# A change to a kernel

A Trainium2 kernel in Tile. Each change is traced through the code before it is run; then its result is given, and at the end why.

## The inputs

From the reference program:

~~~python
D_MODEL = 1024
BATCH = 1
SEQ = 1024
DEPTH = 2
N_MIXERS = 2
N_HEADS = 8
QK_HEAD_DIM = 128
V_HEAD_DIM = 128
KV_RANK = 256
IDX_HEADS = 8
IDX_HEAD_DIM = 64
TOPK_MAX = 256
Q_BLOCK = 128
A_IN = N_HEADS * QK_HEAD_DIM + KV_RANK + IDX_HEADS * IDX_HEAD_DIM + IDX_HEAD_DIM + IDX_HEADS
GMLP_HALF = 2 * D_MODEL
GMLP_GROUPS = 8
GMLP_GROUP_DIM = GMLP_HALF // GMLP_GROUPS
CHUNK = 128
D_FF = -(-8 * D_MODEL // (3 * 256)) * 256
N_MOD = 6
EPS = 1e-6
N_A = (DEPTH + 1) // 2
N_B = DEPTH // 2
kernel_name = 'hybrid_dsa_gmlp_swiglu_adaln'
_drawn_inputs = setup_inputs
def setup_inputs(seed: int = 0) -> dict:
    key = jax.random.key(seed)
    ks = jax.random.split(key, 24)
    f32 = jnp.float32
    nrm = lambda k, shape, s: jax.random.normal(k, shape, f32) * s
    D = D_MODEL
    return {
        'x': nrm(ks[0], (BATCH, SEQ, D), 1.0),
        'c': nrm(ks[1], (BATCH, D), 1.0),
        'mod_w': nrm(ks[2], (DEPTH, D, N_MOD * D), 0.5 * D ** -0.5),
        'mod_b': nrm(ks[3], (DEPTH, N_MOD * D), 0.02),
        'norm_mix_g': 1.0 + nrm(ks[4], (DEPTH, D), 0.02),
        'norm_ffn_g': 1.0 + nrm(ks[5], (DEPTH, D), 0.02),
        'a_w_in': nrm(ks[6], (N_A, D, A_IN), D ** -0.5),
        'a_g_kv': 1.0 + nrm(ks[7], (N_A, KV_RANK), 0.02),
        'a_g_kidx': 1.0 + nrm(ks[8], (N_A, IDX_HEAD_DIM), 0.02),
        'a_b_kidx': nrm(ks[9], (N_A, IDX_HEAD_DIM), 0.02),
        'a_w_uk': nrm(ks[10], (N_A, N_HEADS, QK_HEAD_DIM, KV_RANK), QK_HEAD_DIM ** -0.5),
        'a_w_uv': nrm(ks[11], (N_A, N_HEADS, KV_RANK, V_HEAD_DIM), KV_RANK ** -0.5),
        'a_w_o': nrm(ks[12], (N_A, N_HEADS * V_HEAD_DIM, D), (N_HEADS * V_HEAD_DIM) ** -0.5),
        'b_w_in': nrm(ks[13], (N_B, D, 2 * GMLP_HALF), D ** -0.5),
        'b_ln_g': 1.0 + nrm(ks[14], (N_B, GMLP_HALF), 0.02),
        'b_ln_b': nrm(ks[15], (N_B, GMLP_HALF), 0.02),
        'b_w_s': nrm(ks[16], (N_B, GMLP_GROUPS, CHUNK, CHUNK), 0.5 * CHUNK ** -0.5),
        'b_b_s': 1.0 + nrm(ks[17], (N_B, GMLP_GROUPS, CHUNK), 0.1),
        'b_w_out': nrm(ks[18], (N_B, GMLP_HALF, D), GMLP_HALF ** -0.5),
        'ffn_w_gate': nrm(ks[19], (DEPTH, D, D_FF), D ** -0.5),
        'ffn_w_up': nrm(ks[20], (DEPTH, D, D_FF), D ** -0.5),
        'ffn_w_down': nrm(ks[21], (DEPTH, D_FF, D), D_FF ** -0.5),
        'final_g': 1.0 + nrm(ks[22], (D,), 0.02),
    }
def setup_inputs(seed=0):
    import zlib
    import numpy as np
    out = dict(_drawn_inputs(seed))
    spreads = {}
    factors = {'norm_mix_g': 6.774,
     'norm_ffn_g': 6.822,
     'a_g_kv': 8.0,
     'a_g_kidx': 8.0,
     'a_b_kidx': 8.0,
     'b_ln_g': 47.854,
     'b_ln_b': 47.556,
     'final_g': 8.227,
     'b_b_s': 3.395}
    for name, (base, spread) in spreads.items():
        noise = np.random.default_rng([zlib.crc32(name.encode()), seed]).standard_normal(out[name].shape)
        drawn = base * np.exp(spread * noise) if base else spread * noise
        out[name] = __import__('jax').numpy.asarray(drawn.astype(out[name].dtype))
    for name, factor in factors.items():
        out[name] = (out[name] * factor).astype(out[name].dtype)
    return out
~~~

## The kernel

This version passes the check below.

~~~python
from contextlib import ExitStack
import concourse.bass as bass
import concourse.tile as tile
from concourse import mybir
from concourse.masks import make_identity
from concourse._compat import with_exitstack
F32 = mybir.dt.float32
F32R = mybir.dt.float32r
BF16 = mybir.dt.bfloat16
I32 = mybir.dt.int32
I16 = mybir.dt.int16
AF = mybir.ActivationFunctionType
ALU = mybir.AluOpType
PSUM = bass.MemoryType.PSUM
DRAM = bass.MemoryType.DRAM
P = 128
D = 1024
T = 1024
KT = 8
CW = 512
NH = 8
NB = 8
TOPK = 256
FT = 22
GE = 16
EPS = 1e-6
NEG = -3.0e38
ATT_SCALE = 128 ** -0.5
IDX_SCALE = (8 ** -0.5) * (64 ** -0.5)
VSTEP = (1, 2)
V_MODB, V_NMIX, V_NFFN, V_FIN, V_GKV, V_LNG, V_LNB, V_N = 0, 96, 112, 128, 136, 138, 154, 170
@with_exitstack
def trunk(ctx, tc, xT, c, modT, vec, kgb, w_idx, w_a, wuk, wuv, wo, wg, wu, wd,
          bwu, bwv, bwo, bws, bbs, outT):
    nc = tc.nc
    PE, DVE, ACT, POOL, SP = nc.tensor, nc.vector, nc.scalar, nc.gpsimd, nc.sync
    cst = ctx.enter_context(tc.tile_pool(name="cst", bufs=1))
    pg = ctx.enter_context(tc.tile_pool(name="pg", bufs=37))
    wrp = ctx.enter_context(tc.tile_pool(name="wrp", bufs=2))
    wsp = ctx.enter_context(tc.tile_pool(name="wsp", bufs=8))
    tmp = ctx.enter_context(tc.tile_pool(name="tmp", bufs=4))
    sm = ctx.enter_context(tc.tile_pool(name="sm", bufs=4))
    psa = ctx.enter_context(tc.tile_pool(name="psa", bufs=4, space=PSUM))
    psb = ctx.enter_context(tc.tile_pool(name="psb", bufs=4, space=PSUM))
    drm = ctx.enter_context(tc.tile_pool(name="drm", bufs=1, space=DRAM))
    def page(name, dt=F32):
        return pg.tile([P, 1024], dt, name=name, tag="pg")
    def t2(name, dt=F32):
        return tmp.tile([P, CW], dt, name=name, tag="t2")
    def pa(name):
        return psa.tile([P, CW], F32, name=name, tag="pa")
    def pb(name):
        return psb.tile([P, CW], F32, name=name, tag="pb")
    def hl(name):
        t = pg.tile([P, 2, CW], F32R, name=name, tag="pg")
        return t[:, 0, :], t[:, 1, :]
    def f(ap):
        return ap.bitcast(F32)
    def split_w(src, n, name, pool=None, eng=None, rpool=None):
        pl_, tag = pool or (wsp, "ws")
        rp, rtag = rpool or (wrp, "wr")
        r = rp.tile([P, 1024], F32, name=name + "r", tag=rtag)
        SP.dma_start(r[:, :n], src)
        h = pl_.tile([P, 1024], F32R, name=name + "h", tag=tag)
        l = pl_.tile([P, 1024], F32R, name=name + "l", tag=tag)
        ACT.copy(h[:, :n], r[:, :n])
        (eng or DVE).tensor_sub(l[:, :n], r[:, :n], f(h[:, :n]))
        return h, l
    def kslices(hl, n, w=P):
        h, l = hl
        return [(h[:, k * w:(k + 1) * w], l[:, k * w:(k + 1) * w]) for k in range(n)]
    def mm3(ps, st, mv, first, last):
        sh, sl = st
        mh, ml = mv
        PE.matmul(ps, sh, mh, start=first, stop=False)
        PE.matmul(ps, sh, ml, start=False, stop=False)
        PE.matmul(ps, sl, mh, start=False, stop=last)
    def acc_mm(ps, sts, mvs):
        n = len(sts)
        for i in range(n):
            mm3(ps, sts[i], mvs[i], i == 0, i == n - 1)
    def evac(ps, hi, lo):
        ACT.copy(hi, ps)
        DVE.tensor_sub(lo, ps, f(hi))
    ident = cst.tile([P, P], F32, name="ident")
    make_identity(nc, ident)
    ones = cst.tile([P, P], F32, name="ones")
    DVE.memset(ones, 1.0)
    V = cst.tile([P, V_N], F32, name="V")
    SP.dma_start(V, vec)
    cb = page("cb")
    SP.dma_start(cb, c.to_broadcast([P, D]))
    cact = page("cact")
    ACT.activation(cact, cb, AF.Silu)
    modv = [cst.tile([P, 48], F32, name=f"modv{l}") for l in range(2)]
    asc = [[cst.tile([P, KT], F32, name=f"asc{l}{s}") for s in range(2)] for l in range(2)]
    def mod_dot(l, j, m=None):
        if m is None:
            m = wrp.tile([P, 1024], F32, name="md", tag="wr")
        SP.dma_start(m, modT[l, j])
        dot = sm.tile([P, 1], F32, name="dot")
        DVE.scalar_tensor_tensor(m, m, 1.0, cact, op0=ALU.mult, op1=ALU.mult, accum_out=dot)
        DVE.tensor_add(modv[l][:, j:j + 1], dot, V[:, V_MODB + 48 * l + j:V_MODB + 48 * l + j + 1])
    def mod_a(l, s, k):
        gcol = (V_NFFN if s else V_NMIX) + 8 * l + k
        j = 24 * s + 8 + k
        DVE.scalar_tensor_tensor(asc[l][s][:, k:k + 1], modv[l][:, j:j + 1], 1.0, V[:, gcol:gcol + 1],
                                 op0=ALU.add, op1=ALU.mult)
    def rsqrt_small(v, n):
        s = sm.tile([P, 8], F32, name="rs_s")
        ACT.activation(s[:, :n], v, AF.Sqrt)
        y0 = sm.tile([P, 8], F32, name="rs_y0")
        DVE.reciprocal(y0[:, :n], s[:, :n])
        t = sm.tile([P, 8], F32, name="rs_t")
        DVE.tensor_mul(t[:, :n], y0[:, :n], y0[:, :n])
        DVE.scalar_tensor_tensor(t[:, :n], t[:, :n], -0.5, v, op0=ALU.mult, op1=ALU.mult)
        y = sm.tile([P, 8], F32, name="rs_y")
        DVE.scalar_tensor_tensor(y[:, :n], t[:, :n], 1.5, y0[:, :n], op0=ALU.add, op1=ALU.mult)
        return y
    def rstd_bcast(xs, n_feat, acc=None, sqs=None):
        st = pb("st")
        if acc is None:
            acc = tmp.tile([P, CW], F32, name="acc", tag="acc", bufs=1)
        for k, x in enumerate(xs):
            if k == 0:
                ACT.activation(acc, x, AF.Square)
            else:
                sq = sqs[k] if sqs else t2("sq")
                ACT.activation(sq, x, AF.Square)
                DVE.tensor_add(acc, acc, sq)
        v = sm.tile([P, 8], F32, name="var")
        for b in range(4):
            PE.matmul(st[:, b:b + 1], acc[:, b * P:(b + 1) * P], ones[:, 0:1], start=True, stop=True)
        DVE.tensor_scalar(v[:, :4], st[:, :4], 1.0 / n_feat, EPS, op0=ALU.mult, op1=ALU.add)
        y = rsqrt_small(v[:, :4], 4)
        dg = t2("dg")
        DVE.tensor_mul(dg.rearrange("p (b t) -> p b t", b=4), ident[:, None, :].to_broadcast([P, 4, P]),
                       y[:, :4, None].to_broadcast([P, 4, P]))
        rb = pb("rb")
        PE.matmul(rb, ones, dg, start=True, stop=True)
        return rb
    def norm_k(x, rb, a, sh, k):
        xr = t2("xr")
        DVE.tensor_mul(xr, x, rb)
        h = t2("hf")
        ACT.activation(h, xr, AF.Identity, scale=a[:, k:k + 1], bias=sh[:, k:k + 1])
        hi, lo = hl("h")
        ACT.copy(hi, h)
        (POOL if k % 2 else DVE).tensor_sub(lo, h, f(hi))
        return hi, lo
    def norm_chunk(xp, ch, a, sh):
        cs = slice(ch * CW, ch * CW + CW)
        rb = rstd_bcast([x[:, cs] for x in xp], D)
        return [norm_k(xp[k][:, cs], rb, a, sh, k) for k in range(KT)]
    x0 = [page("x0") for _ in range(KT)]
    for ch in range(2):
        for k in range(KT):
            SP.dma_start(x0[k][:, ch * CW:(ch + 1) * CW], xT[k, :, ch * CW:(ch + 1) * CW])
    rbs = page("rbs")
    acc0 = page("acc0")
    sq0 = [page("sq0") for _ in range(KT)]
    for ch in range(2):
        cs = slice(ch * CW, ch * CW + CW)
        ACT.copy(rbs[:, cs], rstd_bcast([x[:, cs] for x in x0], D, acc0[:, cs], [t[:, cs] for t in sq0]))
    def mod_first(k):
        mod_dot(0, 8 + k, page("md"))
        mod_dot(0, k, page("md"))
        mod_a(0, 0, k)
    mod_first(0)
    wis = kslices(split_w(w_idx, 8 * 72, "wi", pool=(pg, "pg"), rpool=(pg, "pg")), KT, 72)
    wqi = [kslices(split_w(w_a[10 + i], 1024, "wqi", eng=POOL, rpool=(pg, "pg")), KT) for i in range(4)]
    h0 = [[], []]
    kwp = [psa.tile([P, CW], F32, name="kw_ps", tag="pa") for _ in range(2)]
    qip = {(0, 0): pa("qi_ps"), (1, 0): pa("qi_ps")}
    for i in range(4):
        qip[i, 1] = pb("qi_ps")
    Q0 = 256
    def q_in(hlk, ch):
        return [t[:, Q0:] for t in hlk] if ch == 0 else hlk
    for k in range(KT):
        for ch in range(2):
            cs = slice(ch * CW, ch * CW + CW)
            h0[ch].append(norm_k(x0[k][:, cs], rbs[:, cs], asc[0][0], modv[0][:, 0:8], k))
        if k + 1 < KT:
            mod_first(k + 1)
        for ch in range(2):
            mm3(kwp[ch][:72], wis[k], h0[ch][k], k == 0, k == KT - 1)
        for (i, ch), p in qip.items():
            n = CW if ch else CW - Q0
            mm3(p[:, :n], wqi[i][k], q_in(h0[ch][k], ch), k == 0, k == KT - 1)
    kw = page("kw")
    for ch in range(2):
        DVE.tensor_copy(kw[:72, ch * CW:(ch + 1) * CW], kwp[ch][:72])
    qiA = [page("qiA", F32R) for _ in range(2)]
    qiB = [page("qiB", F32R) for _ in range(4)]
    def q_slot(h, ch):
        if ch == 0:
            return qiA[h // 4][:, (h % 4) * 256:(h % 4 + 1) * 256]
        return qiB[h // 2][:, (h % 2) * CW:(h % 2 + 1) * CW]
    def q_out(i, ch, p):
        n = CW if ch else CW - Q0
        q0, q1 = q_slot(2 * i, ch), q_slot(2 * i + 1, ch)
        ACT.copy(q0[0:64], p[0:64, :n])
        DVE.tensor_sub(q0[64:128], p[0:64, :n], f(q0[0:64]))
        ACT.copy(q1[64:128], p[64:128, :n])
        DVE.tensor_sub(q1[0:64], p[64:128, :n], f(q1[64:128]))
    for (i, ch), p in qip.items():
        q_out(i, ch, p)
    for i in range(2, 4):
        p = pa("qi_ps")
        acc_mm(p[:, :CW - Q0], wqi[i], [q_in(a, 0) for a in h0[0]])
        q_out(i, 0, p)
    wc = [kslices(split_w(w_a[8 + i], 1024, "wc", eng=POOL), KT) for i in range(2)]
    knat = page("knat")
    kn = knat[:, :NB * 72].rearrange("p (b d) -> p b d", b=NB)
    for ch in range(2):
        p = pb("kn_ps")
        for b in range(4):
            PE.transpose(p[:, b * 72:(b + 1) * 72], kw[:72, (ch * 4 + b) * P:(ch * 4 + b + 1) * P], ident[:72, :72])
        DVE.tensor_copy(knat[:, ch * 288:(ch + 1) * 288], p[:, :288])
    gb = cst.tile([P, 2, 64], F32, name="gb")
    SP.dma_start(gb, kgb.to_broadcast([P, 128]).rearrange("p (a d) -> p a d", a=2))
    mv = cst.tile([P, NB, 2], F32, name="mv")
    for b in range(NB):
        st6 = sm.tile([P, 6], F32, name="st6")
        DVE.bn_stats(st6, kn[:, b, 0:64])
        DVE.bn_aggr(mv[:, b, :], st6)
    kv_ = sm.tile([P, NB], F32, name="kvar")
    DVE.tensor_scalar(kv_, mv[:, :, 1], EPS, None, op0=ALU.add)
    kr = rsqrt_small(kv_, NB)
    kdup = page("kdup")
    kd = kdup.rearrange("p (b u d) -> p b u d", b=NB, u=2)
    for b in range(NB):
        DVE.tensor_scalar(kd[:, b, 0, :], kn[:, b, 0:64], mv[:, b, 0:1], kr[:, b:b + 1],
                          op0=ALU.subtract, op1=ALU.mult)
    DVE.tensor_mul(kd[:, :, 0, :], kd[:, :, 0, :], gb[:, 0:1, :].to_broadcast([P, NB, 64]))
    DVE.tensor_add(kd[:, :, 1, :], kd[:, :, 0, :], gb[:, 1:2, :].to_broadcast([P, NB, 64]))
    DVE.tensor_copy(kd[:, :, 0, :], kd[:, :, 1, :])
    aw = cst.tile([P, NB, 8], F32, name="aw")
    sg = cst.tile([P, NB, 8], F32, name="sg")
    DVE.tensor_scalar(sg, kn[:, :, 64:72], 0.0, 2.0, op0=ALU.is_ge, op1=ALU.mult)
    DVE.tensor_scalar(sg, sg, -1.0, None, op0=ALU.add)
    DVE.scalar_tensor_tensor(aw, kn[:, :, 64:72], IDX_SCALE, sg, op0=ALU.mult, op1=ALU.mult)
    kiH, kiL = page("kiH", F32R), page("kiL", F32R)
    for ch in range(2):
        p = pb("kT_ps")
        for b in range(4):
            PE.transpose(p[:, b * P:(b + 1) * P], kdup[:, (ch * 4 + b) * P:(ch * 4 + b + 1) * P], ident)
        evac(p, kiH[:, ch * CW:(ch + 1) * CW], kiL[:, ch * CW:(ch + 1) * CW])
    ckv = [(page("ch", F32R), page("cl", F32R)) for _ in range(2)]
    def ckv_chunk(ch):
        cs = slice(ch * CW, ch * CW + CW)
        craw = page("cr").rearrange("p (a t) -> p a t", a=2)
        for i in range(2):
            p = pb("c_ps")
            acc_mm(p, wc[i], h0[ch])
            ACT.copy(craw[:, i, :], p)
        rb = rstd_bcast([craw[:, i, :] for i in range(2)], 256)
        for i in range(2):
            cr = craw[:, i, :]
            DVE.scalar_tensor_tensor(cr, cr, V[:, V_GKV + i:V_GKV + i + 1], rb, op0=ALU.mult, op1=ALU.mult)
            ACT.copy(ckv[i][0][:, cs], cr)
            POOL.tensor_sub(ckv[i][1][:, cs], cr, f(ckv[i][0][:, cs]))
    ckv_chunk(0)
    blocks = list(range(2, NB))
    ng = len(blocks)
    groups = ((0, 1), (2, 3), (4, 5))
    sc, bias = {}, {}
    p24 = page("sc")
    sc[2], sc[4] = p24[:, :384], p24[:, 384:1024]
    for qb in (3, 5):
        sc[qb] = page("sc")[:, :(qb + 1) * P]
    for qb in (6, 7):
        sc[qb] = wsp.tile([P, 1024], F32, name="scw", tag="ws")[:, :(qb + 1) * P]
    for qbs in ((3, 2, 1, 0), (5, 4), (7, 6)):
        t = pg.tile([P, 2048], BF16, name="bias", tag="pg")
        o = 0
        for qb in qbs:
            bias[qb] = t[:, o:o + (qb + 1) * P]
            o += (qb + 1) * P
    for qb in range(2):
        n = (qb + 1) * P
        POOL.memset(bias[qb], 0.0)
        dgn = bias[qb][:, qb * P:n]
        POOL.affine_select(out=dgn, in_=dgn, compare_op=ALU.is_ge, fill=NEG, base=0,
                           pattern=[[-1, P]], channel_multiplier=1)
    def idx_scores(qb):
        n = (qb + 1) * P
        s_ = sc[qb]
        for s0 in range(0, n, CW):
            w = min(CW, n - s0)
            for h in range(8):
                p = pa("lg_ps")
                c0 = (qb - 4) * P if qb >= 4 else (qb - 2) * P
                q = q_slot(h, qb // 4)[:, c0:c0 + P]
                PE.matmul(p[:, :w], q, kiH[:, s0:s0 + w], start=True, stop=False)
                PE.matmul(p[:, :w], q, kiL[:, s0:s0 + w], start=False, stop=True)
                r = p
                ACT.activation(r[:, :w], p[:, :w], AF.Relu, scale=aw[:, qb, h:h + 1])
                if h == 0:
                    DVE.tensor_scalar(s_[:, s0:s0 + w], r[:, :w], sg[:, qb, 0:1], None, op0=ALU.mult)
                else:
                    DVE.scalar_tensor_tensor(s_[:, s0:s0 + w], r[:, :w], sg[:, qb, h:h + 1], s_[:, s0:s0 + w],
                                             op0=ALU.mult, op1=ALU.add)
        dgn = s_[:, qb * P:n]
        POOL.affine_select(out=dgn, in_=dgn, compare_op=ALU.is_ge, fill=NEG, base=0,
                           pattern=[[-1, P]], channel_multiplier=1)
    er = pg.tile([P, 2, 1024], BF16, name="er", tag="pg")
    cnt = cst.tile([P, ng], F32, name="cnt")
    sgn = cst.tile([P, ng], F32, name="sgn")
    nth = cst.tile([P, ng], F32, name="nth")
    cand = cst.tile([P, ng], I32, name="cand")
    rej = cst.tile([P, ng], I32, name="rej")
    need = cst.tile([P, ng], F32, name="need")
    lim = cst.tile([P, ng], F32, name="lim")
    for i, qb in enumerate(blocks):
        POOL.memset(lim[:, i:i + 1], float(2 * TOPK - (qb + 1) * P))
    def count_ge(i, th):
        DVE.tensor_scalar(bias[blocks[i]], sc[blocks[i]], th, None, op0=ALU.is_ge, op1=ALU.add,
                          accum_out=cnt[:, i:i + 1])
    def topk_high(g):
        gs = slice(g[0], g[-1] + 1)
        for i in g:
            count_ge(i, 0.0)
        DVE.tensor_scalar(cand[:, gs], cnt[:, gs], float(TOPK), -1.0, op0=ALU.is_lt, op1=ALU.mult)
        DVE.tensor_scalar(cand[:, gs], cand[:, gs], 1 << 30, None, op0=ALU.bitwise_xor)
        for bit in range(30, 15, -1):
            DVE.tensor_scalar(nth[:, gs], f(cand[:, gs]), -0.999999, -2.0 ** -125, op0=ALU.mult, op1=ALU.add)
            for i in g:
                hw = sc[blocks[i]].bitcast(BF16).rearrange("p (n u) -> p n u", u=2)[:, :, 1]
                ACT.activation(bias[blocks[i]], hw, AF.Sign, bias=nth[:, i:i + 1], scale=1.0,
                               accum_out=sgn[:, i:i + 1])
            DVE.tensor_tensor(rej[:, gs], sgn[:, gs], lim[:, gs], op=ALU.is_lt)
            DVE.tensor_scalar(rej[:, gs], rej[:, gs], float(1 << bit), None, op0=ALU.mult)
            DVE.scalar_tensor_tensor(cand[:, gs], rej[:, gs], 1 << (bit - 1), cand[:, gs],
                                     op0=ALU.bitwise_xor, op1=ALU.bitwise_xor)
    def topk_low(g):
        gs = slice(g[0], g[-1] + 1)
        for bit in range(15, -1, -1):
            for i in g:
                count_ge(i, f(cand[:, i:i + 1]))
            DVE.tensor_scalar(rej[:, gs], cnt[:, gs], float(TOPK), float(1 << bit), op0=ALU.is_lt, op1=ALU.mult)
            DVE.scalar_tensor_tensor(cand[:, gs], rej[:, gs], (1 << bit) >> 1, cand[:, gs],
                                     op0=ALU.bitwise_xor, op1=ALU.bitwise_xor)
        for i in g:
            qb = blocks[i]
            n = (qb + 1) * P
            th = f(cand[:, i:i + 1])
            e, rk = er[:, 0, :n], er[:, 1, :n].bitcast(I16)
            DVE.tensor_scalar(bias[qb], sc[qb], th, None, op0=ALU.is_gt, op1=ALU.add, accum_out=cnt[:, i:i + 1])
            DVE.tensor_scalar(need[:, i:i + 1], cnt[:, i:i + 1], -1.0, float(TOPK), op0=ALU.mult, op1=ALU.add)
            DVE.tensor_scalar(e, sc[qb], th, None, op0=ALU.is_equal)
            DVE.tensor_tensor_scan(rk, e, e, 0.0, op0=ALU.add, op1=ALU.bypass)
            DVE.scalar_tensor_tensor(e, rk, need[:, i:i + 1], e, op0=ALU.is_le, op1=ALU.mult)
            DVE.scalar_tensor_tensor(bias[qb], bias[qb], -1.0, e, op0=ALU.add, op1=ALU.add)
            ACT.activation(bias[qb], bias[qb], AF.Copy, scale=-NEG)
    q_d = drm.tile([NH, P, T], F32, name="q_d")
    o_d = drm.tile([NH, P, CW], F32, name="o_d")
    WQ = {}
    def q_load(h):
        if h < NH:
            WQ[h] = kslices(split_w(w_a[h], 1024, "wq", eng=POOL), KT)
    def q_proj(h):
        w = WQ[h]
        q = wsp.tile([P, 1024], F32, name="qT", tag="ws")
        for ch in range(2):
            p = pb("q_ps")
            acc_mm(p, w, h0[ch])
            ACT.copy(q[:, ch * CW:(ch + 1) * CW], p)
        SP.dma_start(q_d[h], q)
        q_load(h + 1)
    mod_q = [(0, j) for j in range(16, 48)] + [(1, j) for j in range(48)]
    def filler(n=3, pages=False):
        for _ in range(n):
            if mod_q:
                mod_dot(*mod_q.pop(0), page("md") if pages else None)
    q_load(0)
    for i in groups[0]:
        idx_scores(blocks[i])
    for i in groups[2]:
        idx_scores(blocks[i])
    ckv_chunk(1)
    for h in range(0, 1):
        q_proj(h)
    for i in groups[1]:
        idx_scores(blocks[i])
    for h in range(1, 8):
        q_proj(h)
    topk_high(groups[0])
    topk_high(groups[2])
    topk_low(groups[0])
    topk_high(groups[1])
    topk_low(groups[2])
    topk_low(groups[1])
    def split_pg(src, n, name):
        r = wrp.tile([P, 1024], F32, name=name + "r", tag="wr")
        SP.dma_start(r[:, :n], src)
        h, l = hl(name)
        ACT.copy(h[:, :n], r[:, :n])
        POOL.tensor_sub(l[:, :n], r[:, :n], f(h[:, :n]))
        return h, l
    K = [[None] * NH for _ in range(2)]
    VV = [[None] * 4 for _ in range(2)]
    def prep(h, ch):
        cs = slice(ch * CW, ch * CW + CW)
        hp = h // 2
        wk = kslices(split_pg(wuk[h], 256, "wk"), 2)
        K[ch][h] = kh, kl = hl("k")
        p = pa("k_ps")
        acc_mm(p, wk, [(a[:, cs], b[:, cs]) for a, b in ckv])
        evac(p, kh, kl)
        if h % 2 == 0:
            wv = kslices(split_pg(wuv[hp], 512, "wv"), 2, 256)
            VV[ch][hp] = vh, vl = page("vh", F32R), page("vl", F32R)
            for b2 in range(2):
                p = pa("v_ps")
                for s in range(2):
                    b = 4 * ch + 2 * b2 + s
                    acc_mm(p[:, s * 256:(s + 1) * 256],
                           [(hh[:, b * P:(b + 1) * P], ll[:, b * P:(b + 1) * P]) for hh, ll in ckv], wv)
                evac(p, vh[:, b2 * CW:(b2 + 1) * CW], vl[:, b2 * CW:(b2 + 1) * CW])
        q = t2("q")
        SP.dma_start(q, q_d[h, :, cs])
        qh, ql = hl("q")
        ACT.copy(qh, q)
        POOL.tensor_sub(ql, q, f(qh))
        return qh, ql
    def scores(h, ch, q, Sp):
        qh, ql = q
        for qs in range(4):
            qb = 4 * ch + qs
            n = (qb + 1) * P
            if n > CW or qs in (0, 3):
                S = wsp.tile([P, 1024], F32, name="S", tag="ws")
                off = 0
            else:
                off = qs * (qs + 1) // 2 * P
            S_ = S[:, off:off + n]
            Sp.append(S_)
            nm = sm.tile([P, 4], F32, name="nm")
            for ci, s0 in enumerate(range(0, n, CW)):
                w_ = min(CW, n - s0)
                kh, kl = K[ci][h]
                p = pa("s_ps")
                mm3(p[:, :w_], (qh[:, qs * P:(qs + 1) * P], ql[:, qs * P:(qs + 1) * P]),
                    (kh[:, :w_], kl[:, :w_]), True, True)
                DVE.tensor_tensor_reduce(S_[:, s0:s0 + w_], p[:, :w_], bias[qb][:, s0:s0 + w_], 1.0,
                                         (nm[:, 0:1] if ci else NEG), ALU.add, ALU.max,
                                         accum_out=nm[:, ci:ci + 1])
                lastc = ci
            DVE.tensor_scalar(nm[:, 2:3], nm[:, lastc:lastc + 1], -ATT_SCALE, None, op0=ALU.mult)
            den = sm.tile([P, 2], F32, name="den")
            ACT.activation(S_, S_, AF.Exp, bias=nm[:, 2:3], scale=ATT_SCALE, accum_out=den[:, 0:1])
            DVE.reciprocal(den[:, 1:2], den[:, 0:1])
            ACT.activation(S_, S_, AF.Copy, scale=den[:, 1:2])
            yield
    oB = []
    def values(h, ch, Sp):
        nsb = 4 * (ch + 1)
        po = pa("o_ps")
        for sb in range(nsb):
            q0 = max(0, sb - 4 * ch)
            p = pb("pt_ps")
            for qs in range(q0, 4):
                PE.transpose(p[:, qs * P:(qs + 1) * P], Sp[qs][:, sb * P:(sb + 1) * P], ident)
            c0 = q0 * P
            ph, pl = hl("pT")
            ACT.copy(ph[:, c0:], p[:, c0:])
            DVE.tensor_sub(pl[:, c0:], p[:, c0:], f(ph[:, c0:]))
            vo = (sb % 4) * 256 + (h % 2) * P
            vh, vl = VV[sb // 4][h // 2]
            mm3(po[:, c0:], (vh[:, vo:vo + P], vl[:, vo:vo + P]),
                (ph[:, c0:], pl[:, c0:]), sb == 0, sb == nsb - 1)
            yield
        if ch:
            oh, ol = hl("o")
            evac(po, oh, ol)
            oB.append((oh, ol))
        else:
            o = t2("o")
            ACT.copy(o, po)
            SP.dma_start(o_d[h], o)
    units = [(h, ch) for ch in range(2) for h in range(NH)]
    qs_ = {0: prep(*units[0])}
    Sps = {}
    def steps(g, n):
        for _ in range(n):
            next(g, None)
    for u in range(len(units) + 1):
        if u + 1 < len(units):
            qs_[u + 1] = prep(*units[u + 1])
        sg_ = vg_ = None
        if u < len(units):
            Sps[u] = []
            sg_ = scores(*units[u], qs_.pop(u), Sps[u])
        if u:
            vg_ = values(*units[u - 1], Sps.pop(u - 1))
        for _ in range(5):
            if vg_ is not None:
                steps(vg_, VSTEP[units[u - 1][1]])
            if sg_ is not None:
                steps(sg_, 1)
        if vg_ is not None:
            steps(vg_, 10)
        if u < len(units) and units[u][1]:
            filler(3)
    for k in range(KT):
        mod_a(0, 1, k)
    x1 = [page("x1") for _ in range(KT)]
    def residual(ps, xk, ch, gate, src=None):
        cs = slice(ch * CW, ch * CW + CW)
        DVE.scalar_tensor_tensor(xk[:, cs], ps, gate, (xk[:, cs] if src is None else src), op0=ALU.mult, op1=ALU.add)
    h1 = [None, None]
    for ch in range(2):
        if ch == 0:
            os_ = []
            for h in range(NH):
                o = t2("o")
                SP.dma_start(o, o_d[h])
                oh, ol = hl("o")
                ACT.copy(oh, o)
                POOL.tensor_sub(ol, o, f(oh))
                os_.append((oh, ol))
        else:
            os_ = oB
        for m in range(KT):
            w = kslices(split_w(wo[m], 1024, "wo", eng=POOL), KT)
            xs = t2("xs")
            SP.dma_start(xs, xT[m, :, ch * CW:(ch + 1) * CW])
            p = pa("y_ps")
            acc_mm(p, w, os_)
            residual(p, x1[m], ch, modv[0][:, 16 + m:17 + m], xs)
        h1[ch] = norm_chunk(x1, ch, asc[0][1], modv[0][:, 24:32])
    def ffn(l, x, h, pieces, filler):
        f0 = 0
        for pi, nf in enumerate(pieces):
            act = [[None] * nf for _ in range(2)]
            def gate_up(i, ch, w):
                pgt = pa("g_ps")
                acc_mm(pgt, w[0], h[ch])
                s = t2("sil")
                ACT.activation(s, pgt, AF.Silu)
                pu = pb("u_ps")
                acc_mm(pu, w[1], h[ch])
                DVE.tensor_mul(s, s, pu)
                ah, al = hl("act")
                ACT.copy(ah, s)
                POOL.tensor_sub(al, s, f(ah))
                act[ch][i] = (ah, al)
            def load(i):
                return [kslices(split_w(src[l, f0 + i], 1024, "wgu"), KT) for src in (wg, wu)]
            skew = 2 if pi == 0 else 1
            for i0 in range(0, nf, skew):
                idx = list(range(i0, min(nf, i0 + skew)))
                ws = [load(i) for i in idx]
                for ch in range(2):
                    for i, w in zip(idx, ws):
                        gate_up(i, ch, w)
                for i in idx:
                    filler()
            last = pi == len(pieces) - 1
            for chs in ([[0], [1]] if last else [[0, 1]]):
                for m in range(KT):
                    w = kslices(split_w(wd[l, m, :, f0 * P:(f0 + nf) * P], nf * P, "wd"), nf)
                    for ch in chs:
                        p = pa("d_ps")
                        acc_mm(p, w, act[ch])
                        residual(p, x[m], ch, modv[l][:, 40 + m:41 + m])
                if last:
                    yield chs[0]
            f0 += nf
    PIECES = [6, 6, 5, 5]
    h2 = [None, None]
    for ch in ffn(0, x1, h1, PIECES, filler):
        if ch == 0:
            while mod_q:
                mod_dot(*mod_q.pop(0))
            for s in range(2):
                for k in range(KT):
                    mod_a(1, s, k)
        h2[ch] = norm_chunk(x1, ch, asc[1][0], modv[1][:, 0:8])
    z_d = drm.tile([NB, P, 2 * D], F32, name="z_d")
    st = cst.tile([P, NB, 4, 6], F32, name="zst")
    for fc in range(4):
        wv = []
        for k2 in range(4):
            w = split_w(bwv[fc, k2], 1024, "wbv", pool=(pg, "pg") if fc % 2 else None)
            wv += kslices(w, 2, 512)
        for b in range(NB):
            p = pb("z_ps")
            o = (b % 4) * P
            acc_mm(p, [(hh[:, o:o + P], ll[:, o:o + P]) for hh, ll in h2[b // 4]], wv)
            z = t2("z")
            ACT.activation(z, p, AF.Gelu)
            DVE.bn_stats(st[:, b, fc, :], z)
            SP.dma_start(z_d[b, :, fc * CW:(fc + 1) * CW], z)
    zmv = cst.tile([P, NB, 2], F32, name="zmv")
    for b in range(NB):
        DVE.bn_aggr(zmv[:, b, :], st[:, b].rearrange("p a s -> p (a s)"))
    zv = sm.tile([P, NB], F32, name="zvar")
    DVE.tensor_scalar(zv, zmv[:, :, 1], EPS, None, op0=ALU.add)
    zr_ = rsqrt_small(zv, NB)
    zr = cst.tile([P, NB], F32, name="zr")
    DVE.tensor_copy(zr, zr_)
    h3 = [None, None]
    for g in range(8):
        ws3 = pg.tile([P, 8, P], F32, name="ws3", tag="pg")
        wc = sm.tile([P, 2, P], F32R, name="wc", bufs=2)
        SP.dma_start(ws3[:, 0, :], bws[:, g * P:(g + 1) * P])
        POOL.affine_select(out=ws3[:, 0, :], in_=ws3[:, 0, :], compare_op=ALU.is_ge, fill=0.0, base=0,
                           pattern=[[1, P]], channel_multiplier=-1)
        SP.dma_start(ws3[:, 2, :], bbs[:, g * P:(g + 1) * P].to_broadcast([P, P]))
        ACT.copy(wc[:, 0, :], ws3[:, 0, :])
        DVE.tensor_sub(wc[:, 1, :], ws3[:, 0, :], f(wc[:, 0, :]))
        p = pb("rw_ps")
        PE.matmul(p[:, :P], ones, ws3[:, 0, :], start=True, stop=True)
        ACT.copy(ws3[:, 1, :], p[:, :P])
        vn = []
        for i in range(2):
            zg = page("zg")
            vh_, vl_ = page("vnh", F32R), page("vnl", F32R)
            src = z_d[i * 4:(i + 1) * 4, :, g * 256:(g + 1) * 256].rearrange("b p e -> p b e")
            SP.dma_start(zg.rearrange("p (b e) -> p b e", b=4), src)
            for b in range(4):
                DVE.tensor_scalar(zg[:, b * 256:(b + 1) * 256], zg[:, b * 256:(b + 1) * 256],
                                  zmv[:, i * 4 + b, 0:1], zr[:, i * 4 + b:i * 4 + b + 1],
                                  op0=ALU.subtract, op1=ALU.mult)
            ACT.copy(vh_, zg)
            POOL.tensor_sub(vl_, zg, f(vh_))
            vn.append((vh_, vl_))
        ys = [[None, None], [None, None]]
        for e in range(2):
            j = 2 * g + e
            b2 = ws3[:, 3 + e, :]
            DVE.scalar_tensor_tensor(b2, ws3[:, 1, :], V[:, V_LNB + j:V_LNB + j + 1], ws3[:, 2, :],
                                     op0=ALU.mult, op1=ALU.add)
            wus = kslices(split_w(bwu[j], 1024, "wbu"), KT)
            for ch in range(2):
                pu = pa("bu_ps")
                acc_mm(pu, wus, h2[ch])
                u = t2("u")
                ACT.activation(u, pu, AF.Gelu)
                pm = pb("mx_ps")
                for b in range(4):
                    o = b * 256 + e * P
                    mm3(pm[:, b * P:(b + 1) * P], (vn[ch][0][:, o:o + P], vn[ch][1][:, o:o + P]),
                        (wc[:, 0, :], wc[:, 1, :]), True, True)
                y = t2("y")
                DVE.scalar_tensor_tensor(y.rearrange("p (b t) -> p b t", b=4), pm.rearrange("p (b t) -> p b t", b=4),
                                         V[:, V_LNG + j:V_LNG + j + 1], b2[:, None, :].to_broadcast([P, 4, P]),
                                         op0=ALU.mult, op1=ALU.add)
                DVE.tensor_mul(y, y, u)
                yh, yl = hl("y")
                ACT.copy(yh, y)
                DVE.tensor_sub(yl, y, f(yh))
                ys[ch][e] = (yh, yl)
        last = g == 7
        for chs in ([[0], [1]] if last else [[0, 1]]):
            for m4 in range(2):
                w = split_w(bwo[m4, g], 1024, "wbo")
                for mi in range(4):
                    m = m4 * 4 + mi
                    wm = [(w[0][:, (mi * 2 + k) * P:(mi * 2 + k + 1) * P],
                           w[1][:, (mi * 2 + k) * P:(mi * 2 + k + 1) * P]) for k in range(2)]
                    for ch in chs:
                        p = pa("bo_ps")
                        acc_mm(p, wm, ys[ch])
                        residual(p, x1[m], ch, modv[1][:, 16 + m:17 + m])
            if last:
                h3[chs[0]] = norm_chunk(x1, chs[0], asc[1][1], modv[1][:, 24:32])
    for ch in ffn(1, x1, h3, PIECES, lambda: None):
        cs = slice(ch * CW, ch * CW + CW)
        rb = rstd_bcast([x[:, cs] for x in x1], D)
        for k in range(KT):
            o = t2("o")
            DVE.scalar_tensor_tensor(o, x1[k][:, cs], V[:, V_FIN + k:V_FIN + k + 1], rb, op0=ALU.mult, op1=ALU.mult)
            SP.dma_start(outT[k, :, cs], o)
def _layout(i):
    import numpy as np
    def ca(a):
        return np.ascontiguousarray(a)
    def wt(w, width=128):
        k, m = w.shape
        return ca(w.reshape(k // 128, 128, m // width, width).transpose(2, 1, 0, 3)).reshape(m // width, 128, -1)
    def cols(v):
        return np.reshape(v, (-1, 128)).T
    i = {k: np.asarray(v) for k, v in i.items()}
    a = {}
    a["xT"] = ca(i["x"][0].T).reshape(8, 128, 1024)
    a["c"] = ca(i["c"].reshape(1, 1024))
    a["modT"] = ca(i["mod_w"].transpose(0, 2, 1)).reshape(2, 48, 128, 1024)
    a["vec"] = ca(np.concatenate([cols(i[n]) for n in (
        "mod_b", "norm_mix_g", "norm_ffn_g", "final_g", "a_g_kv", "b_ln_g", "b_ln_b")], axis=1))
    a["kgb"] = ca(np.concatenate([i["a_g_kidx"], i["a_b_kidx"]], axis=1))
    win = i["a_w_in"][0]
    a["w_idx"] = ca(win[:, 1792:1864].reshape(8, 128, 72).transpose(1, 0, 2)).reshape(128, 576)
    a["w_a"] = wt(win[:, :1792])
    uk = i["a_w_uk"][0]
    a["wuk"] = ca(uk.transpose(0, 2, 1).reshape(8, 2, 128, 128).transpose(0, 2, 1, 3)).reshape(8, 128, 256)
    uv = i["a_w_uv"][0]
    a["wuv"] = ca(uv.reshape(4, 2, 2, 128, 128).transpose(0, 3, 2, 1, 4)).reshape(4, 128, 512)
    a["wo"] = wt(i["a_w_o"][0])
    a["wg"] = np.stack([wt(i["ffn_w_gate"][l]) for l in range(2)])
    a["wu"] = np.stack([wt(i["ffn_w_up"][l]) for l in range(2)])
    a["wd"] = np.stack([wt(i["ffn_w_down"][l]) for l in range(2)])
    bi = i["b_w_in"][0]
    a["bwu"] = wt(bi[:, :2048])
    bv = bi[:, 2048:].reshape(4, 2, 128, 4, 512)
    a["bwv"] = ca(bv.transpose(3, 0, 2, 1, 4)).reshape(4, 4, 128, 1024)
    bo = i["b_w_out"][0].reshape(8, 2, 128, 2, 4, 128)
    a["bwo"] = ca(bo.transpose(3, 0, 2, 4, 1, 5)).reshape(2, 8, 128, 1024)
    a["bws"] = ca(i["b_w_s"][0].transpose(2, 0, 1)).reshape(128, 1024)
    a["bbs"] = ca(i["b_b_s"].reshape(1, 1024))
    return a
def kernel(**inputs):
    import numpy as np
    import concourse.bacc as bacc
    from concourse.bass_utils import run_bass_kernel_spmd
    arrays = _layout(inputs)
    nc = bacc.Bacc("TRN2", target_bir_lowering=False, num_devices=1)
    args = [nc.dram_tensor(n, a.shape, mybir.dt.from_np(a.dtype), kind="ExternalInput").ap()
            for n, a in arrays.items()]
    args.append(nc.dram_tensor("outT", (8, 128, 1024), F32, kind="ExternalOutput").ap())
    with tile.TileContext(nc) as tc:
        trunk(tc, *args)
    r = run_bass_kernel_spmd(nc, [arrays], core_ids=[0])
    o = np.asarray(r.results[0]["outT"])
    return np.ascontiguousarray(o.reshape(1024, 1024).T).reshape(1, 1024, 1024)
~~~

## The check

Each version is built for the chip and then run in the instruction-level simulator with its race detector on. The run must end, and the outputs must be finite and agree with the reference within bounds. A version can fail by a data race, a semaphore race, a deadlock, NaN or inf, wrong values, a read of memory that it has not written, or a refusal by the build. The simulator fills memory that was never written with NaN and refuses most reads of bytes that still belong to an earlier tile. Tile gives a tile its slot at its first write; tiles of one tag take their slots in the order in which the code first writes them, while other ready work may be reordered; a deadlock over slots is found when the kernel is built.

## Change 1, to the kernel above

~~~diff
--- before.py
+++ after.py
@@ -28,6 +28,9 @@
 ATT_SCALE = 128 ** -0.5
 IDX_SCALE = (8 ** -0.5) * (64 ** -0.5)
 VSTEP = (1, 2)
+SKEW = 2
+G_MIX = (2, 8, 4)
+G_FFN = (2, 5, 6)
 V_MODB, V_NMIX, V_NFFN, V_FIN, V_GKV, V_LNG, V_LNB, V_N = 0, 96, 112, 128, 136, 138, 154, 170
 @with_exitstack
 def trunk(ctx, tc, xT, c, modT, vec, kgb, w_idx, w_a, wuk, wuv, wo, wg, wu, wd,
@@ -36,13 +39,19 @@
     PE, DVE, ACT, POOL, SP = nc.tensor, nc.vector, nc.scalar, nc.gpsimd, nc.sync
     cst = ctx.enter_context(tc.tile_pool(name="cst", bufs=1))
     pg = ctx.enter_context(tc.tile_pool(name="pg", bufs=37))
-    wrp = ctx.enter_context(tc.tile_pool(name="wrp", bufs=2))
-    wsp = ctx.enter_context(tc.tile_pool(name="wsp", bufs=8))
-    tmp = ctx.enter_context(tc.tile_pool(name="tmp", bufs=4))
     sm = ctx.enter_context(tc.tile_pool(name="sm", bufs=4))
     psa = ctx.enter_context(tc.tile_pool(name="psa", bufs=4, space=PSUM))
     psb = ctx.enter_context(tc.tile_pool(name="psb", bufs=4, space=PSUM))
     drm = ctx.enter_context(tc.tile_pool(name="drm", bufs=1, space=DRAM))
+    grp = ExitStack()
+    def group(nwr, nws, nt, tag="t2"):
+        nonlocal wrp, wsp, tmp
+        grp.close()
+        wrp = grp.enter_context(tc.tile_pool(name="wrp", bufs=nwr))
+        wsp = grp.enter_context(tc.tile_pool(name="wsp", bufs=nws))
+        tmp = grp.enter_context(tc.tile_pool(name="tmp", bufs=nt))
+    wrp = wsp = tmp = None
+    group(2, 8, 4)
     def page(name, dt=F32):
         return pg.tile([P, 1024], dt, name=name, tag="pg")
     def t2(name, dt=F32):
@@ -82,6 +91,8 @@
     def evac(ps, hi, lo):
         ACT.copy(hi, ps)
         DVE.tensor_sub(lo, ps, f(hi))
+    SUM_ENG = {1: POOL, 2: POOL, 5: DVE, 6: POOL, 7: POOL}
+    LO_ENG = {1: DVE, 2: DVE, 3: DVE, 4: POOL, 5: DVE, 6: DVE, 7: POOL}
     ident = cst.tile([P, P], F32, name="ident")
     make_identity(nc, ident)
     ones = cst.tile([P, P], F32, name="ones")
@@ -510,7 +521,149 @@
     def residual(ps, xk, ch, gate, src=None):
         cs = slice(ch * CW, ch * CW + CW)
         DVE.scalar_tensor_tensor(xk[:, cs], ps, gate, (xk[:, cs] if src is None else src), op0=ALU.mult, op1=ALU.add)
-    h1 = [None, None]
+    g_d = drm.tile([FT, P, T], F32, name="g_d")
+    def mv_new():
+        return {"raw": [], **{j: [] for j in range(1, 8)}}
+    def part(raw, op, other, k, eng):
+        hi, lo = hl("mv")
+        if op is None:
+            s = raw
+        else:
+            s = tmp.tile([P, CW], F32, name="ms", tag="st", bufs=3)
+            eng.tensor_tensor(s, raw, other, op=op)
+        ACT.copy(hi, s)
+        (POOL if k % 2 else DVE).tensor_sub(lo, s, f(hi))
+        return hi, lo
+    def norm_raw(x, rb, a, sh, k, h):
+        xr = t2("xr")
+        DVE.tensor_mul(xr, x, rb)
+        ACT.activation(h, xr, AF.Identity, scale=a[:, k:k + 1], bias=sh[:, k:k + 1])
+    def moving(xp, ch, a, sh, B):
+        cs = slice(ch * CW, ch * CW + CW)
+        rb = rstd_bcast([x[:, cs] for x in xp], D)
+        for k in range(4):
+            if ch == 0:
+                r = page("hA")
+                r = r[:, :CW], r[:, CW:]
+                B["raw"].append(r)
+            else:
+                r = t2("hb"), t2("hd")
+            for i in range(2):
+                norm_raw(xp[k + 4 * i][:, cs], rb, a, sh, k + 4 * i, r[i])
+            if ch == 0:
+                B[2].append(part(r[0], None, None, k, None))
+                B[4].append(part(r[1], ALU.subtract, r[0], k, POOL))
+            else:
+                a_, c_ = B["raw"][k]
+                b_, d_ = r
+                B[3].append(part(b_, ALU.subtract, d_, k, DVE))
+                B[5].append(part(d_, None, None, k + 1, None))
+                B[1].append(part(a_, ALU.add, d_, k, DVE))
+                B[6].append(part(a_, ALU.add, b_, k + 1, POOL))
+                B[7].append(part(c_, ALU.add, d_, k, DVE))
+    def ffn(l, x, B, pieces, filler):
+        H = CW
+        def load(i):
+            r = []
+            for src in (wg, wu):
+                t = wrp.tile([P, 1024], F32, name="wgu", tag="wr")
+                SP.dma_start(t, src[l, i])
+                r += [t[:, :H], t[:, H:]]
+            return r
+        def combo(r, j, i):
+            a11, a12, a21, a22 = r
+            o = {3: (a11, None, None), 4: (a22, None, None), 5: (a11, a12, ALU.add), 2: (a21, a22, ALU.add),
+                 1: (a11, a22, ALU.add), 6: (a11, a21, ALU.subtract), 7: (a12, a22, ALU.subtract)}[j]
+            t = wsp.tile([P, 2, H], F32R, name="wst", tag="ws")
+            if o[1] is None:
+                s = o[0]
+            else:
+                s = tmp.tile([P, H], F32, name="wsum", tag="st", bufs=3)
+                SUM_ENG[j].tensor_tensor(s, o[0], o[1], op=o[2])
+            ACT.copy(t[:, 0], s)
+            LO_ENG[j].tensor_sub(t[:, 1], s, f(t[:, 0]))
+            return [(t[:, 0, k * P:(k + 1) * P], t[:, 1, k * P:(k + 1) * P]) for k in range(4)]
+        def prod(ps, r, j, i, first=True):
+            w = combo(r, j, i)
+            for k in range(4):
+                sh, sl = w[k]
+                mh, ml = B[j][k]
+                PE.matmul(ps, sh, mh, start=first and k == 0, stop=False)
+                PE.matmul(ps, sh, ml, start=False, stop=False)
+                PE.matmul(ps, sl, mh, start=False, stop=k == 3)
+        def early(i, r):
+            p4, p2 = pa("p4"), pa("p2")
+            prod(p4, r, 4, i)
+            v = t2("v")
+            ACT.copy(v, p4)
+            prod(p2, r, 2, i)
+            uA = t2("uA")
+            DVE.tensor_add(uA, v, p2)
+            return p2, uA, v
+        def late(i, r, e):
+            p3 = pb("p3")
+            prod(p3, r, 3, i)
+            u = t2("u")
+            ACT.copy(u, p3)
+            p5 = pb("p5")
+            prod(p5, r, 5, i)
+            gB = t2("gB")
+            DVE.tensor_add(gB, u, p5)
+            ACT.activation(gB, gB, AF.Silu)
+            if e is None:
+                e = early(i, r)
+            p2, uA, v = e
+            DVE.tensor_sub(v, v, p5)
+            p1 = pb("p1")
+            prod(p1, r, 1, i)
+            DVE.tensor_add(u, u, p1)
+            prod(p2, r, 6, i, False)
+            DVE.tensor_sub(u, u, p2)
+            DVE.tensor_mul(u, u, gB)
+            SP.dma_start(g_d[i, :, CW:], u)
+            prod(p1, r, 7, i, False)
+            DVE.tensor_add(v, v, p1)
+            ACT.activation(v, v, AF.Silu)
+            DVE.tensor_mul(v, v, uA)
+            SP.dma_start(g_d[i, :, :CW], v)
+        rs = [load(i) for i in range(SKEW)]
+        es = [early(i, rs[i]) for i in range(SKEW)]
+        yield None
+        for i in range(FT):
+            late(i, rs[i] if i < SKEW else load(i), es[i] if i < SKEW else None)
+            filler()
+        starts = [sum(pieces[:i]) for i in range(len(pieces))]
+        def get(pi, i, ch):
+            r = t2("ga")
+            SP.dma_start(r, g_d[starts[pi] + i, :, ch * CW:(ch + 1) * CW])
+            hi, lo = hl("act")
+            ACT.copy(hi, r)
+            (POOL if i % 2 else DVE).tensor_sub(lo, r, f(hi))
+            return hi, lo
+        act = {}
+        todo = [(pi, i, ch) for pi, nf in enumerate(pieces) for ch in range(2) for i in range(nf)]
+        def fetch(n):
+            for _ in range(n):
+                if todo:
+                    k = todo.pop(0)
+                    act[k] = get(*k)
+        fetch(2 * pieces[0])
+        for pi, nf in enumerate(pieces):
+            f0 = starts[pi]
+            last = pi == len(pieces) - 1
+            for chs in ([[0], [1]] if last else [[0, 1]]):
+                for m in range(KT):
+                    w = kslices(split_w(wd[l, m, :, f0 * P:(f0 + nf) * P], nf * P, "wd"), nf)
+                    for ch in chs:
+                        p = pa("d_ps")
+                        acc_mm(p, w, [act[pi, i, ch] for i in range(nf)])
+                        residual(p, x[m], ch, modv[l][:, 40 + m:41 + m])
+                    if not last:
+                        fetch(2)
+                if last:
+                    yield chs[0]
+    PIECES = [6, 6, 5, 5]
+    M0 = mv_new()
     for ch in range(2):
         if ch == 0:
             os_ = []
@@ -530,48 +683,14 @@
             p = pa("y_ps")
             acc_mm(p, w, os_)
             residual(p, x1[m], ch, modv[0][:, 16 + m:17 + m], xs)
-        h1[ch] = norm_chunk(x1, ch, asc[0][1], modv[0][:, 24:32])
-    def ffn(l, x, h, pieces, filler):
-        f0 = 0
-        for pi, nf in enumerate(pieces):
-            act = [[None] * nf for _ in range(2)]
-            def gate_up(i, ch, w):
-                pgt = pa("g_ps")
-                acc_mm(pgt, w[0], h[ch])
-                s = t2("sil")
-                ACT.activation(s, pgt, AF.Silu)
-                pu = pb("u_ps")
-                acc_mm(pu, w[1], h[ch])
-                DVE.tensor_mul(s, s, pu)
-                ah, al = hl("act")
-                ACT.copy(ah, s)
-                POOL.tensor_sub(al, s, f(ah))
-                act[ch][i] = (ah, al)
-            def load(i):
-                return [kslices(split_w(src[l, f0 + i], 1024, "wgu"), KT) for src in (wg, wu)]
-            skew = 2 if pi == 0 else 1
-            for i0 in range(0, nf, skew):
-                idx = list(range(i0, min(nf, i0 + skew)))
-                ws = [load(i) for i in idx]
-                for ch in range(2):
-                    for i, w in zip(idx, ws):
-                        gate_up(i, ch, w)
-                for i in idx:
-                    filler()
-            last = pi == len(pieces) - 1
-            for chs in ([[0], [1]] if last else [[0, 1]]):
-                for m in range(KT):
-                    w = kslices(split_w(wd[l, m, :, f0 * P:(f0 + nf) * P], nf * P, "wd"), nf)
-                    for ch in chs:
-                        p = pa("d_ps")
-                        acc_mm(p, w, act[ch])
-                        residual(p, x[m], ch, modv[l][:, 40 + m:41 + m])
-                if last:
-                    yield chs[0]
-            f0 += nf
-    PIECES = [6, 6, 5, 5]
+        if ch == 0:
+            group(*G_FFN)
+        else:
+            F0 = ffn(0, x1, M0, PIECES, filler)
+            next(F0)
+        moving(x1, ch, asc[0][1], modv[0][:, 24:32], M0)
     h2 = [None, None]
-    for ch in ffn(0, x1, h1, PIECES, filler):
+    for ch in F0:
         if ch == 0:
             while mod_q:
                 mod_dot(*mod_q.pop(0))
@@ -579,6 +698,7 @@
                 for k in range(KT):
                     mod_a(1, s, k)
         h2[ch] = norm_chunk(x1, ch, asc[1][0], modv[1][:, 0:8])
+    group(*G_MIX)
     z_d = drm.tile([NB, P, 2 * D], F32, name="z_d")
     st = cst.tile([P, NB, 4, 6], F32, name="zst")
     for fc in range(4):
@@ -602,7 +722,7 @@
     zr_ = rsqrt_small(zv, NB)
     zr = cst.tile([P, NB], F32, name="zr")
     DVE.tensor_copy(zr, zr_)
-    h3 = [None, None]
+    M1 = mv_new()
     for g in range(8):
         ws3 = pg.tile([P, 8, P], F32, name="ws3", tag="pg")
         wc = sm.tile([P, 2, P], F32R, name="wc", bufs=2)
@@ -667,14 +787,20 @@
                         acc_mm(p, wm, ys[ch])
                         residual(p, x1[m], ch, modv[1][:, 16 + m:17 + m])
             if last:
-                h3[chs[0]] = norm_chunk(x1, chs[0], asc[1][1], modv[1][:, 24:32])
-    for ch in ffn(1, x1, h3, PIECES, lambda: None):
+                if chs[0] == 0:
+                    group(*G_FFN)
+                else:
+                    F1 = ffn(1, x1, M1, PIECES, lambda: None)
+                    next(F1)
+                moving(x1, chs[0], asc[1][1], modv[1][:, 24:32], M1)
+    for ch in F1:
         cs = slice(ch * CW, ch * CW + CW)
         rb = rstd_bcast([x[:, cs] for x in x1], D)
         for k in range(KT):
             o = t2("o")
             DVE.scalar_tensor_tensor(o, x1[k][:, cs], V[:, V_FIN + k:V_FIN + k + 1], rb, op0=ALU.mult, op1=ALU.mult)
             SP.dma_start(outT[k, :, cs], o)
+    grp.close()
 def _layout(i):
     import numpy as np
     def ca(a):
~~~

### Trace

1. The hunks, in diff order.
- Constants `SKEW = 2`, `G_MIX = (2, 8, 4)`, `G_FFN = (2, 5, 6)` are added.
- `wrp`, `wsp`, `tmp` move behind `group(nwr, nws, nt)`, which closes and reopens the three SBUF pools; the first call is `group(2, 8, 4)`.
- `SUM_ENG`, `LO_ENG` choose engines for weight sums and low parts.
- `norm_chunk` plus `ffn` become `moving`, `part`, and an `ffn` made of seven products per tile (`combo`, `prod`, `early`, `late`). They use tags "pg", "wr", "ws", "t2", "st", "pa", "pb" and a DRAM tile `g_d` of `[22, 128, 1024]`.
- The output loop for layer 0 calls `group(*G_FFN)` at `ch == 0`, and `next(F0)` before `moving` at `ch == 1`.
- `group(*G_MIX)` precedes the gMLP; the last gMLP group does the same for layer 1 with `F1`; `grp.close()` ends it.

2. Names and scopes. `nonlocal wrp, wsp, tmp` needs a binding in `trunk`; `wrp = wsp = tmp = None` gives it, ahead of the first call. `split_w`, `t2` and `mod_dot` look the names up when called, so they see the current pools. SBUF pools close in reverse order of opening, and nothing in SBUF is opened after them. No fault here.

3. Space. The old three pools take 2·4096 + 8·4096 + (4·2048 + 2048) = 51,200 bytes per partition. `G_FFN` takes 2·4096 + 5·4096 = 28,672, plus "t2" 6·2048 = 12,288, "st" 3·2048 = 6,144 and "acc" 2,048, in all 49,152. That is 2,048 bytes less than the code that fits, and `G_MIX` equals the old sizes.

4. Do tiles outlive their group? At `ch == 0` the `wo` products are already written and `os_` is in "pg". At the `G_MIX` switch `h2` is in "pg" and `F0` is exhausted. At g = 7 the second half calls `split_w` again in the new pools, and `ys` is in "pg". No later read of a closed pool's tile is visible.

5. The algebra. With a11, a12 the halves of the gate tile, a21, a22 those of the up tile, and B11=a_, B21=c_, B12=b_, B22=d_: M2=(a21+a22)a_, M4=a22(c_−a_), M3=a11(b_−d_), M5=(a11+a12)d_, M1=(a11+a22)(a_+d_), M7=(a12−a22)(c_+d_). Product 6 uses `(a11, a21, ALU.subtract)`, the negative of the usual M6, and accumulates on `p2`; `DVE.tensor_sub(u, u, p2)` then gives M3+M1−M2+M6, which is the up result of chunk 1. `v` ends as M4−M5+M1+M7, the gate of chunk 0, and `uA`=M4+M2 is its up. The values are right.

6. PSUM resumption. `prod(p2, r, 6, i, False)` starts with `start=False` on a bank whose bits were set by product 2. The Trainium skill states that a matmul without `first_mm` adds where the bit is set and that `last_mm` has no effect, so on the chip it adds. The DVE read between is a tracked dependency on the same tile. Each tile is one bank, so no other group's start clears it.

7. Pages of "pg" during `moving` at `ch == 1`. Held: `x1` 8, raw 4, B[2] 4, B[4] 4, so 20; `oB` is consumed. Each k adds five pages and then frees raw[k]: peaks 25, 29, 33, and at k=3 17+20 = 37. The pool has 37, so this fits with none to spare.

8. Tag "wr" at `next(F0)`. The first line of work is `rs = [load(i) for i in range(SKEW)]`. Each `load` takes two tiles: `for src in (wg, wu): t = wrp.tile(... tag="wr")`. With SKEW = 2 that is four "wr" tiles: gate0, up0, gate1, up1. `G_FFN` gives `bufs=nwr=2`. Earlier "wr" tiles (`wo` raws) are read out and free. gate0 and up0 take both slots. When are they released? Their readers include `late(0, rs[0], es[0])`, which calls `combo` on them for products 3, 5, 1, 6 and 7. So gate1's first write, `SP.dma_start(t, src[l, i])`, must wait until late(0)'s last combination has read up0.

9. Can late(0) run without gate1? Between them in code order stand early(0), early(1) and `moving` for chunk 1. early(1) calls `combo(rs[1], 4)` and `combo(rs[1], 2)`, which read up1, a tile without a slot yet. Those combinations first write "ws" tiles `wst`; late(0)'s own `wst` tiles come later under the same tag, and tiles of one tag are first written in code order. So late(0)'s combinations wait for early(1)'s, which wait for load(1), which waits for late(0)'s reads. That is a closed cycle: up1 load → release of up0 → late(0) combos → early(1) combos → up1 load.

10. Might reordering break it? Other ready work may move ahead, but this cycle is made of slot order and data reads. No tag gives an exit: five "ws" slots do not help, because the order of first writes holds whatever the count.

11. Tag "t2" as an independent check, supposing step 9 did not bind. early(0) and early(1) write `v`, `uA` twice, so four of six slots are held until late(0) and late(1), whose `B[3]`, `B[5]` come from `moving` of chunk 1. In `moving`, `norm_raw` writes xr (slot 5), then hb (slot 6); xr is freed and the second xr takes slot 5. The next first write is `hd`, made by `ACT.activation(h, xr, ...)`, while it reads that second xr. `hb` is still wanted by `part(b_, ALU.subtract, d_, ...)`, which needs `hd`. Seven slots are needed with six present: held v0, uA0, v1, uA1, hb, xr. A second cycle, and it would arise on every schedule too.

12. Other places, briefly. "pa" holds p4, p2 twice, four slots; p4 frees after its copy. `g_d` is written by `late` and read by `get` through one tracked DRAM tile. `fetch` runs 2·6 = 12 pages after all `late` calls are written, by when the B pages free. POOL operands in `combo`, `part` and `LO_ENG` are all SBUF, legal given that GpSimd cannot reach PSUM.

13. Weighing. Algebra, space and page count hold. Two slot cycles stand, the "wr"/"ws" one at the start of layer 0's `ffn` being met first and both being independent of timing. The forecast is that the build finds a deadlock over slots; the expected failure is D.

Verdict before the run: it deadlocks (chance of passing: 3 in 100).

### Result

The version deadlocked.

~~~text
DeadlockException: Deadlock detected!
Tile wgu_5833 (needed by I-5834, InstDMACopy from kernel.py::570) is waiting for a slot of tag 'wr' of pool 'wrp' (bufs=2); all of that tag's slots are held by wgu_5829, wgu_5831.
If the tiles on a line above must be live at the same time, raise bufs= for their tag or give some of them another tag.
  line 850, in kernel: with tile.TileContext(nc) as tc:
~~~

## Why change 1 failed

Another version passed the same check. Against the failing version (the hunks that bear on the fault; 4 others are left out):

~~~diff
--- before.py
+++ after.py
@@ -30,7 +30,9 @@
 VSTEP = (1, 2)
 SKEW = 2
 G_MIX = (2, 8, 4)
-G_FFN = (2, 5, 6)
+G_FFN = (4, 3, 4)
+G_OT = 6
+G_ST = 2
 V_MODB, V_NMIX, V_NFFN, V_FIN, V_GKV, V_LNG, V_LNB, V_N = 0, 96, 112, 128, 136, 138, 154, 170
 @with_exitstack
 def trunk(ctx, tc, xT, c, modT, vec, kgb, w_idx, w_a, wuk, wuv, wo, wg, wu, wd,
@@ -522,6 +526,8 @@
         cs = slice(ch * CW, ch * CW + CW)
         DVE.scalar_tensor_tensor(xk[:, cs], ps, gate, (xk[:, cs] if src is None else src), op0=ALU.mult, op1=ALU.add)
     g_d = drm.tile([FT, P, T], F32, name="g_d")
+    def ot(name):
+        return tmp.tile([P, CW], F32, name=name, tag="ot", bufs=G_OT)
     def mv_new():
         return {"raw": [], **{j: [] for j in range(1, 8)}}
     def part(raw, op, other, k, eng):
@@ -561,8 +567,14 @@
                 B[1].append(part(a_, ALU.add, d_, k, DVE))
                 B[6].append(part(a_, ALU.add, b_, k + 1, POOL))
                 B[7].append(part(c_, ALU.add, d_, k, DVE))
+    x_d = [drm.tile([KT, P, T], F32, name="x_d") for _ in range(2)]
+    def x_save(x, ch):
+        cs = slice(ch * CW, ch * CW + CW)
+        for k in range(KT):
+            SP.dma_start(x_d[0][k, :, cs], x[k][:, cs])
     def ffn(l, x, B, pieces, filler):
         H = CW
+        nst = [0]
         def load(i):
             r = []
             for src in (wg, wu):
@@ -573,64 +585,71 @@
         def combo(r, j, i):
             a11, a12, a21, a22 = r
             o = {3: (a11, None, None), 4: (a22, None, None), 5: (a11, a12, ALU.add), 2: (a21, a22, ALU.add),
-                 1: (a11, a22, ALU.add), 6: (a11, a21, ALU.subtract), 7: (a12, a22, ALU.subtract)}[j]
-            t = wsp.tile([P, 2, H], F32R, name="wst", tag="ws")
+                 1: (a11, a22, ALU.add), 6: (a21, a11, ALU.subtract), 7: (a12, a22, ALU.subtract)}[j]
+            nst[0] += 1
+            if nst[0] % 3:
+                t = pg.tile([P, 2, H], F32R, name="wst", tag="pg")
+            else:
+                t = wsp.tile([P, 2, H], F32R, name="wst", tag="ws")
             if o[1] is None:
                 s = o[0]
             else:
-                s = tmp.tile([P, H], F32, name="wsum", tag="st", bufs=3)
+                s = tmp.tile([P, H], F32, name="wsum", tag="st", bufs=G_ST)
                 SUM_ENG[j].tensor_tensor(s, o[0], o[1], op=o[2])
             ACT.copy(t[:, 0], s)
             LO_ENG[j].tensor_sub(t[:, 1], s, f(t[:, 0]))
             return [(t[:, 0, k * P:(k + 1) * P], t[:, 1, k * P:(k + 1) * P]) for k in range(4)]
-        def prod(ps, r, j, i, first=True):
+        def prod(ps, r, j, i):
             w = combo(r, j, i)
             for k in range(4):
                 sh, sl = w[k]
                 mh, ml = B[j][k]
-                PE.matmul(ps, sh, mh, start=first and k == 0, stop=False)
+                PE.matmul(ps, sh, mh, start=k == 0, stop=False)
                 PE.matmul(ps, sh, ml, start=False, stop=False)
                 PE.matmul(ps, sl, mh, start=False, stop=k == 3)
         def early(i, r):
             p4, p2 = pa("p4"), pa("p2")
             prod(p4, r, 4, i)
-            v = t2("v")
+            v = ot("v")
             ACT.copy(v, p4)
             prod(p2, r, 2, i)
-            uA = t2("uA")
+            uA = ot("uA")
             DVE.tensor_add(uA, v, p2)
-            return p2, uA, v
+            return uA, v, p2
         def late(i, r, e):
             p3 = pb("p3")
             prod(p3, r, 3, i)
-            u = t2("u")
+            u = ot("u")
             ACT.copy(u, p3)
             p5 = pb("p5")
             prod(p5, r, 5, i)
-            gB = t2("gB")
+            gB = ot("gB")
             DVE.tensor_add(gB, u, p5)
             ACT.activation(gB, gB, AF.Silu)
             if e is None:
                 e = early(i, r)
-            p2, uA, v = e
+            uA, v, n2 = e
+            DVE.tensor_sub(u, u, n2)
             DVE.tensor_sub(v, v, p5)
             p1 = pb("p1")
             prod(p1, r, 1, i)
             DVE.tensor_add(u, u, p1)
-            prod(p2, r, 6, i, False)
-            DVE.tensor_sub(u, u, p2)
+            DVE.tensor_add(v, v, p1)
+            p6 = pa("p6")
+            prod(p6, r, 6, i)
+            DVE.tensor_add(u, u, p6)
             DVE.tensor_mul(u, u, gB)
             SP.dma_start(g_d[i, :, CW:], u)
-            prod(p1, r, 7, i, False)
-            DVE.tensor_add(v, v, p1)
+            p7 = pb("p7")
+            prod(p7, r, 7, i)
+            DVE.tensor_add(v, v, p7)
             ACT.activation(v, v, AF.Silu)
             DVE.tensor_mul(v, v, uA)
             SP.dma_start(g_d[i, :, :CW], v)
-        rs = [load(i) for i in range(SKEW)]
-        es = [early(i, rs[i]) for i in range(SKEW)]
+        es = [early(i, load(i)) for i in range(SKEW)]
         yield None
         for i in range(FT):
-            late(i, rs[i] if i < SKEW else load(i), es[i] if i < SKEW else None)
+            late(i, load(i), es[i] if i < SKEW else None)
             filler()
         starts = [sum(pieces[:i]) for i in range(len(pieces))]
         def get(pi, i, ch):
@@ -648,6 +667,9 @@
                     k = todo.pop(0)
                     act[k] = get(*k)
         fetch(2 * pieces[0])
+        x[:] = [page("x1") for _ in range(KT)]
+        for k in range(KT):
+            SP.dma_start(x[k], x_d[0][k])
         for pi, nf in enumerate(pieces):
             f0 = starts[pi]
             last = pi == len(pieces) - 1
@@ -689,6 +711,7 @@
             F0 = ffn(0, x1, M0, PIECES, filler)
             next(F0)
         moving(x1, ch, asc[0][1], modv[0][:, 24:32], M0)
+        x_save(x1, ch)
     h2 = [None, None]
     for ch in F0:
         if ch == 0:
~~~

The tag 'wr' runs out in `ffn`. `rs = [load(i) for i in range(SKEW)]` makes four `wgu` tiles, while `G_FFN = (2, 5, 6)` gives that tag two slots. The message shows it: wgu_5829 and wgu_5831 hold both slots and wgu_5833, the third tile, waits.

The first two tiles, gate and up of tile 0, stay live because `late(i, rs[i] if i < SKEW else load(i), ...)` reads them again for products 3, 5, 1, 6 and 7. `late(0)` cannot go first: its `wst` tiles of tag "ws" come in code order after those of `early(1)`, and `early(1)` reads the up tile of `rs[1]`, which never gets a slot. `late(0)` also needs `B[3]`, which `moving` for chunk 1 fills later. The circle closes on every schedule.

The deciding rule: by the statement of the check a slot is taken at first write, in code order within a tag; it is freed only after the tile's last access.

The repair cures it. `es = [early(i, load(i)) for i in range(SKEW)]` lets each tile die after `early`, `late(i, load(i), ...)` fetches it again, and `G_FFN = (4, 3, 4)` gives four slots. The lines blamed are new with change 1; the earlier kernel's `split_w` freed each raw tile after its split.

On a chip. The build stops while the instructions are being ordered, so no program exists and nothing reaches a chip.

The trace in hindsight. Steps 8 and 9 decided it, and the message confirms step 8's tile: the third `wgu` tile, behind two held slots.

Step 7 miscounts twice. It leaves out `cact`, a "pg" page that `mod_dot` still reads: `mod_q` starts with 80 entries and attention takes 8·3 = 24, so 56 remain. It also counts `raw[k]` beside the fifth new page, whose first write, `ACT.copy(hi, s)`, comes only after `raw[k]` has been read for the last time into `s`, so each of its peaks is one too high. In layer 0 the two slips cancel: the peak is 16 + 20 + 1 = 37 of 37 pages, so the fit in step 7 and the "page count hold" of step 13 stand (recounted, not run). The passing version saves `x1` with `x_save` and reloads it, which frees those eight pages.

Step 11's second cycle recounts as right (not run): seven "t2" slots against six. The passing version lacks it, since `ot("v")` and `ot("uA")` leave "t2".

To carry over. When a change issues part of a later tile's work early and keeps its inputs for a second use, count the tiles of each tag live across the gap against `bufs`. Include pages that older code still reads, such as `cact` here.
